# A change to a kernel

A Trainium2 kernel in raw Bass. Each change is traced through the code before it is run; then its result is given, and at the end why.

## The inputs

From the reference program:

~~~python
D_MODEL = 2048
BATCH = 1
SEQ = 512
DEPTH = 2
GRID_W = 64
HEAD_DIM = 128
A_HEADS = 8
A_KV_HEADS = 2
B_HEADS = 4
B_Q_LORA = 512
B_KV_LORA = 256
B_NOPE = 128
B_ROPE = 64
B_V = 128
C_HEADS = 4
WIN_ROWS = 8
WIN_COLS = 16
D_MIX = A_HEADS * HEAD_DIM + B_HEADS * B_V + C_HEADS * HEAD_DIM
Q_BLOCK = 128
ROPE_THETA = 10000.0
NORM_EPS = 1e-6
IN_SPLITS = (
    A_HEADS * HEAD_DIM,
    A_KV_HEADS * HEAD_DIM,
    A_KV_HEADS * HEAD_DIM,
    A_HEADS * HEAD_DIM,
    B_Q_LORA,
    B_KV_LORA,
    B_ROPE,
    B_HEADS * B_V,
    C_HEADS * HEAD_DIM,
    C_HEADS * HEAD_DIM,
    C_HEADS * HEAD_DIM,
    C_HEADS * HEAD_DIM,
)
D_IN = sum(IN_SPLITS)
D_MIX_2 = D_MODEL
EPS = 1e-6
SWA_HEAD_DIM = 64
SWA_HEADS = D_MIX_2 // 2 // SWA_HEAD_DIM
SWA_KV_HEADS = 4
SWA_GROUP = SWA_HEADS // SWA_KV_HEADS
SWA_WIDTH = SWA_HEADS * SWA_HEAD_DIM
SWA_KV_WIDTH = SWA_KV_HEADS * SWA_HEAD_DIM
WINDOW = 128
ROT_DIM = SWA_HEAD_DIM // 4
ROPE_THETA_2 = 500000.0
SG_GROUPS = 8
def setup_inputs(seed=0):
    out = dict(first_inputs(seed))
    for name, value in second_inputs(seed + 1).items():
        if name != "x":
            out[name + "_2"] = value
    return out
def setup_inputs(seed=0):
    import zlib
    import numpy as np
    out = dict(_drawn_inputs(seed))
    spreads = {}
    factors = {'b_mod_2': 4.894,
     'g_post_2': 4.7,
     'swa_sinks_2': 37.338,
     'sg_b_2': 4.845,
     'sg_ln_g_2': 8.0,
     'sg_ln_b_2': 47.18,
     'gla_b_gate_2': 6.691,
     'gla_norm_g_2': 5.774}
    for name, (base, spread) in spreads.items():
        noise = np.random.default_rng([zlib.crc32(name.encode()), seed]).standard_normal(out[name].shape)
        drawn = base * np.exp(spread * noise) if base else spread * noise
        out[name] = __import__('jax').numpy.asarray(drawn.astype(out[name].dtype))
    for name, factor in factors.items():
        out[name] = (out[name] * factor).astype(out[name].dtype)
    return out
~~~

## The kernel

This version passes the check below. Parts that the changes do not touch are left out, as marked.

~~~python
from contextlib import ExitStack
import numpy as np
import concourse.bass as bass
from concourse import mybir
F32 = mybir.dt.float32
F32R = mybir.dt.float32r
I32 = mybir.dt.int32
ALU = mybir.AluOpType
ACT = mybir.ActivationFunctionType
AX = mybir.AxisListType
P = 128
SEQ = 512
TT = SEQ // P
DM = 2048
KC = DM // P
PW = 512
# ... lines 17 to 23 left out
HD = 128
A_H, A_KV, B_H, C_H = 8, 2, 4, 4
B_Q, B_KV, B_NOPE, B_ROPE, B_V = 512, 256, 128, 64, 128
GRID_W = 64
DIN1 = 5952
A_Q0, B_CQ0, B_CKV0, B_G0, C_Q0 = 0, 2560, 3072, 3392, 3904
B_CKV_W = B_KV + B_ROPE
LEAD = 2
DVE_LINKS1, DVE_LINKS2 = 301, 293
SC_A, SC_B, SC_C = HD ** -0.5, (B_NOPE + B_ROPE) ** -0.5, HD ** -0.5
Y_B, Y_C = 1024, 1536
# ... lines 35 to 39 left out
S_H, S_KV, S_D, ROT = 16, 4, 64, 16
S_SC = S_D ** -0.5
SG_G, SG_C = 8, 64
G_H, G_DK, G_DV, G_RANK, CHUNK = 4, 64, 128, 16, 64
PAIRS = S_H // 2 * TT
LEVELS = 6
# ... lines 46 to 49 left out
    def __init__(self, sem, per, credit=0):
        self.sem, self.per, self.credit = sem, per, credit
        self.made = 0
    def at(self, blk, l, n):
        return l * self.per[blk] + (self.credit + n + (2 * self.per[0] if blk else 0))
# ... lines 55 to 61 left out
    row, col = t // GRID_W, t % GRID_W
# ... lines 63 to 91 left out
        half = CHUNK >> (n + 1)
# ... lines 93 to 101 left out
def build(nc, io, only_first=False):
    with ExitStack() as ctx:
# ... lines 104 to 108 left out
        def sb(name, shape, dt=F32, at=None):
# ... lines 110 to 130 left out
        ident = sb("ident", [P, P])
# ... lines 132 to 135 left out
        cols = sb("cols", [P, 96])
# ... lines 137 to 165 left out
        PP, ZQ, ZT, ZK, ZV = 0, 4096, 8192, 10240, 12288
        def view(first, *shape, of=zone):
            size = int(np.prod(shape))
            names = "abcd"[:len(shape)]
            v = of[:, first:first + size]
            if len(shape) == 1:
                return v
            return v.rearrange(f"p ({' '.join(names)}) -> p {' '.join(names)}",
                               **{n: s for n, s in zip(names, shape)})
# ... lines 175 to 179 left out
        bank = [ctx.enter_context(nc.psum_tensor(f"bank{i}", [P, 512], F32)) for i in range(8)]
        LIN, JOB, OUTB, SCORE, TURN = bank[0:4], bank[0:2], bank[6:8], bank[4:6], bank[2:4]
        G_SUM, G_TURN = bank[2:4], bank[6:8]
# ... lines 183 to 191 stand in the diff
        x_dram = io["out"].rearrange("o (t p) d -> p (o t) d", p=P)
        x_in = io["x"].rearrange("o (t p) d -> p (o t) d", p=P)
        def sem(name):
            return ctx.enter_context(nc.semaphore(name))
        def count(name, per1, per2=None, credit=0):
            return Count(sem(name), (per1, per1 if per2 is None else per2), credit)
# ... lines 198 to 209 left out
        lin_done = count("lin_done", NP * TT, NP2 * TT, credit=1)
        lin_free = [count(f"lin_free{t}", NP, NP2, credit=1) for t in range(TT)]
# ... lines 212 to 221 stand in the diff
        turn_done = count("turn_done", UNITS, PAIRS, credit=4)
        pt_done = count("pt_done", UNITS, PAIRS, credit=2)
        pv_done = count("pv_done", UNITS, PAIRS, credit=4)
        fin_done = count("fin_done", UNITS, PAIRS, credit=2)
        sq_done = count("sq_done", TT + TT * NOUT, TT + TT * NOUT)
        tanh_done = count("tanh_done", 16, 16)
        prep = count("prep", 12, 18, credit=2 * TT)
        XR_READY, A_READY, BTM_READY, QPE_READY = 0, 1, 2, 3
# ... lines 230 to 234 left out
        S_READY, LA_READY, SG_READY, QC_READY, Y_READY = 8, 9, 10, 11, 13
# ... lines 236 to 265 left out
        mod_ev = count("mod_ev", NIN, 0, credit=1)
# ... lines 267 to 269 left out
        def apart(eng):
            if eng not in aside:
                aside[eng] = sem(f"aside{len(aside)}")
            eng.sem_inc(aside[eng], 1)
        block = ctx.enter_context(nc.Block())
        qT_c, kT_c, v_c = view(ZT, C_H, SEQ), view(ZK, C_H, SEQ), view(ZV, TT, PW)
        g_c = view(ZQ, C_H, GM, GRID_W)
        q_a, kv_a = view(ZQ, TT, A_H * HD), view(ZV, TT, 2 * A_KV * HD)
        qT_a, kT_a = view(ZT, 4, SEQ), view(ZK, A_KV, SEQ)
        cq_b, ckv_b = view(ZQ, TT, B_Q), view(ZV, TT, B_CKV_W)
# ... lines 280 to 282 left out
        cqT, ckvT = view(0, 4, SEQ, of=late), view(2048, 2, SEQ, of=late)
# ... lines 284 to 292 left out
        def ring_free(p, j):
            if j == RH - 1:
                return lin_done, p * TT
            return w_used, p * (ND - 1) + (j - RH + 1 if j >= RH else j - RH + 2)
# ... lines 297 to 309 stand in the diff
                    v=lambda h, kt: kv_a[:, kt, (A_KV + h // 4) * HD:(A_KV + h // 4 + 1) * HD], y=0, j0=9)
        BR_B = dict(name="B", first=48, heads=B_H, scores=scores_b, v=lambda h, kt: v_b[:, kt, h * HD:(h + 1) * HD],
                    y=Y_B, j0=19)
        def turn_job(srcs, width, dst, scale=1.0):
            return ("turn", srcs, width, dst, scale)
        def mm_job(groups, n, dst, scale=1.0):
# ... lines 316 to 330 stand in the diff
        JOBS_B2 = [mm_job([(cqT[:, r, tok(t)], wuq_h[:, r, :, B_NOPE:]) for r in range(4)], B_H * B_ROPE,
                          qpe[:, t, :], SC_B) for t in range(TT)] + \
                  [mm_job([(wuq_h[:, r, h, 0:B_NOPE], cqT[:, r, :]) for r in range(4)], SEQ, None, SC_B)
                   for h in range(B_H)] + \
                  [mm_job([(wukv_h[:, r, h, 0:B_NOPE], ckvT[:, r, :]) for r in range(2)], SEQ, None)
                   for h in range(B_H)] + \
                  [mm_job([(ckvT[:, r, tok(t)], wukv_h[:, r, :, B_NOPE:]) for r in range(2)], SEQ, v_b[:, t, :])
# ... lines 338 to 344 stand in the diff
        def by_pairs(ap):
            return ap.rearrange("p (r g d) -> p g r d", r=4, g=2)
        def keys_of(n):
            return [n] if n == 0 else [n - 1, n]
        qT_p, kT_p = view(ZT, 4, SEQ), view(ZK, 2, SEQ)
        probs_p, probsT_p = view(PP, 3, 2, 2 * P + 4), view(PP + 2048, 4, SEQ)
        SINK = 2 * P
# ... lines 352 to 361 stand in the diff
        gelu_tmp = view(ZT, TT * PW)
        qk_g, vv_g = view(ZV, TT, 2, G_H * G_DK), view(ZK, TT, G_H * G_DV)
        gate_w, gate_b, gla_g = view(PP + 3136, 256), view(PP + 3392, 256), view(PP + 3648, G_DV)
# ... lines 365 to 378 left out
        J_CG, J_GATE, J_SGT, J_SG = 11, 12, 14, 16
# ... lines 380 to 517 left out
        def _(pe):
            def panel(blk, l, p, width=PW, src=None, n0=0, row=None, between=None, finished=0):
                if src is not None:
                    for k in range(4):
                        turns(blk, l, n0, k, src)
                for j in range(ND):
                    pe.wait_ge(lo_done.sem, lo_done.at(blk, l, p * ND + j + 1))
                    for a in range(2):
                        k = 2 * j + a
                        hi_w, lo_w = whi[:, j % RH, a, 0:width], wlo[:, j % RH, a, 0:width]
                        if src is not None:
                            pe.wait_ge(xp_free.sem, xp_free.at(blk, l, n0 + k + 1))
                            if k + 4 < KC:
                                turns(blk, l, n0, k + 4, src)
                        for t in range(TT):
                            if k == 0:
                                pe.wait_ge(lin_free[t].sem, lin_free[t].at(blk, l, p))
                            out = LIN[t][:, 0:width]
                            hi_x, lo_x = act_hi[:, k, tok(t)], act_lo[:, k, tok(t)]
                            pe.matmul(out, hi_x, lo_w, start=(k == 0), stop=False)
                            pe.matmul(out, hi_x, hi_w, start=False, stop=False)
                            mm = pe.matmul(out, lo_x, hi_w, start=False, stop=(k == KC - 1))
                            if k == KC - 1:
                                mm.then_inc(lin_done.sem, 1)
                    if j < ND - 1:
                        mm.then_inc(w_used.sem, 1)
                    if j == 0 and row is not None:
                        mod_row_sum(l, row, finished)
                    if between:
                        between(j)
            def turns(blk, l, n0, k, src):
# ... lines 549 to 552 left out
                if blk == 0 and n0 == 0 and k % (KC // 2) == 0:
                    pe.wait_ge(prep.sem, prep.at(0, l, (2 * k // KC - 1) * TT))
                if src is xs and k % (KC // 2) == 0:
                    pe.wait_ge(prep.sem, prep.at(blk, l, XS_READY + (2 * k // KC + 1) * TT))
# ... lines 557 to 560 left out
            def job(blk, l, n, jb):
                kind, parts, width, dst, scale = jb
                pe.wait_ge(job_ev.sem, job_ev.at(blk, l, n + 1 - 2))
# ... lines 564 to 574 stand in the diff
                pe.wait_ge(exp_done.sem, exp_done.at(blk, l, u + 1 - 2))
                parts = br["scores"](i // 4, i % 4)
                for r, (lhs, rhs) in enumerate(parts):
                    mm = pe.matmul(SCORE[u % 2][:, 0:P * len(range(TT))], lhs, rhs, start=(r == 0),
                                   stop=(r == len(parts) - 1))
                mm.then_inc(score_done.sem, 1)
            def turn(blk, l, br, i):
# ... lines 582 to 584 left out
                for kt in range(len(range(TT))):
                    mm = pe.transpose(TURN[u % 2][:, tok(kt)], probs[:, u % 4, tok(kt)], ident[:, :])
                mm.then_inc(turn_done.sem, 1)
            def pv(blk, l, br, i):
# ... lines 589 to 591 left out
                tiles = range(TT)
                for n, kt in enumerate(tiles):
# ... lines 594 to 606 stand in the diff
                        pv(blk, l, br, i - 3)
            def mod_row_sum(l, p, finished=0):
                pe.wait_ge(fin_done.sem, fin_done.at(0, l, finished))
                pe.wait_ge(mod_used.sem, mod_used.at(0, l, (p + 1) * KC))
                pe.wait_ge(mod_ev.sem, mod_ev.at(0, l, p))
                pe.matmul(MSUM[0:1, :], ones[:, 0:1], macc[:, :], start=True, stop=True).then_inc(mod_sum.sem, 1)
            def banks_free(l, panels, blk=0):
                for t in range(TT):
                    pe.wait_ge(lin_free[t].sem, lin_free[t].at(blk, l, panels))
# ... lines 616 to 622 left out
            pe.transpose(JOB[0][:, 0:KC], rows_c[0:KC, :], ident[0:KC, 0:KC]).then_inc(boot_pe, 1)
            pe.wait_ge(boot_dve, 1)
            with pe.Fori(0, 2) as l:
                pe.wait_ge(small_in.sem, small_in.at(0, l, 48))
                pe.wait_ge(lin_free[0].sem, lin_free[0].at(0, l, 0))
                job(0, l, 0, turn_job([rows[0:KC + 6, :]], P, None))
                pe.wait_ge(job_ev.sem, job_ev.at(0, l, 1))
                for t in range(TT):
                    pe.wait_ge(boot_x[t], 16)
# ... lines 632 to 664 stand in the diff
                n = BR_B["j0"]
                for jb in JOBS_B1:
                    job(0, l, n, jb)
# ... lines 668 to 673 stand in the diff
                pe.wait_ge(prep.sem, prep.at(0, l, QPE_READY + 1))
                for jb in JOBS_B3:
                    job(0, l, n, jb)
                    n += 1
                pe.wait_ge(job_ev.sem, job_ev.at(0, l, n))
# ... lines 679 to 685 left out
            def pair_job(l, n):
                x, c, _ = turned_pair(n)
# ... lines 688 to 694 stand in the diff
                ks = keys_of(n)
                w = P * len(ks)
# ... lines 697 to 703 stand in the diff
                nk = len(keys_of(i % 4))
                pe.wait_ge(exp_done.sem, exp_done.at(1, l, i + 1))
                pe.wait_ge(pt_done.sem, pt_done.at(1, l, i))
                for e in range(2):
                    for x in range(nk):
                        c = SINK - (nk - x) * P
                        mm = pe.transpose(PAIR_TURN[:, tok(e * nk + x)], probs_p[:, i % 3, e, c:c + P], ident[:, :])
                mm.then_inc(turn_done.sem, 1)
            def pair_pv(l, i):
# ... lines 713 to 715 left out
                for e, h in enumerate(pair_heads(i // 4)):
                    v = (S_KV + h // 4) * S_D
                    c = e * S_D
                    for x, kt in enumerate(ks):
                        mm = pe.matmul(PAIR_OUT[i % 2][:, c:c + S_D], probsT_p[:, i % 4, tok(e * len(ks) + x)], kv_s[:, kt, v:v + S_D],
# ... lines 721 to 736 stand in the diff
                        pair_pv(l, i - 3)
                pe.wait_ge(fin_done.sem, fin_done.at(1, l, PAIRS))
            def ajob(l, n, parts):
                pe.wait_ge(ajob_ev.sem, ajob_ev.at(1, l, n + 1 - 2))
                for lhs, rhs, c, w in parts:
                    mm = pe.matmul(G_SUM[n % 2][:, c:c + w], lhs, rhs, start=True, stop=True)
                mm.then_inc(ajob_done.sem, 1)
            def decay_sums(l, n, level, pr):
                ajob(l, n, [(gsum[:, level, :], la[:, 2 * pr + i, :], i * 256, 256) for i in range(2)])
            def level_turns(l, g, level, t):
# ... lines 747 to 751 left out
                for w in range(2):
                    for hp in range(2):
                        src = qk_g[:, t, w, tok(hp)] if level == LEVELS else qke[:, s % 2, t % 2, w, tok(hp)]
                        mm = pe.transpose(G_TURN[g % 2][:, tok(2 * w + hp)], src, ident[:, :])
# ... lines 756 to 808 left out
            def gla(l):
# ... lines 810 to 847 left out
                for t in range(TT):
                    apart(pe)
                    for hp in range(2):
# ... lines 851 to 853 left out
                        for half in range(2):
                            for e in range(2):
                                mm = pe.matmul(bank[2 * t + e][half * CHUNK:(half + 1) * CHUNK, tok(hp)],
                                               qcT[e * G_DK:(e + 1) * G_DK, t, hp, half * CHUNK:(half + 1) * CHUNK],
                                               state[e * G_DK:(e + 1) * G_DK, 2 * t + half, hp, :], start=False, stop=True)
                    mm.then_inc(go_done.sem, 1)
                pe.wait_ge(go_free.sem, go_free.at(1, l, 2 * TT))
            with pe.Fori(0, 2) as l:
                pe.wait_ge(small_in.sem, small_in.at(1, l, 96))
                pe.wait_ge(lin_free[0].sem, lin_free[0].at(1, l, 0))
                job(1, l, 0, turn_job([rows[0:88, :]], P, None))
# ... lines 865 to 874 stand in the diff
                panel(1, l, 8, between=lambda j: gate_sums(l) if j == 4 else None)
                panel(1, l, 9)
                panel(1, l, 10, between=lambda j: spatial(l, j))
# ... lines 878 to 884 left out
        def _(act):
# ... lines 886 to 891 left out
            def panel(blk, l, p, take, width=PW, after=True, next_width=PW, between=None, turned=None, row=None):
                if turned:
                    for k in range(2 * LEAD):
                        turned(k)
                for j in range(LEAD, ND):
                    split_hi(blk, l, p, j, width)
                    if turned:
                        turned(2 * j)
                        turned(2 * j + 1)
                    if between:
                        between(j)
                if after:
                    for j in range(LEAD):
                        split_hi(blk, l, p + 1, j, next_width)
                if row is not None:
                    mod_row_out(l, row)
                if take:
                    take(l, p)
# ... lines 910 to 999 left out
            def attention(blk, l, br):
                n = 4 * br["heads"]
                for i in range(n + 2):
                    if i >= 2:
                        take_turn(blk, l, br, i - 2)
                    if i < n:
                        exp(blk, l, br, i)
# ... lines 1007 to 1043 left out
            act.activation(ctmp[:, :], JOB[0][:, 0:KC], ACT.Tanh, scale=0.5).then_inc(boot_act, 1)
            for t in range(TT):
                act.dma_start(Y[:, t, :], x_in[:, t, :]).then_inc(boot_x[t], 16)
            with act.Fori(0, 2) as l:
                for j in range(LEAD):
                    split_hi(0, l, 0, j)
                act.wait_ge(job_ev.sem, job_ev.at(0, l, 1))
                in_panel(l, 0, take_copy(lambda t, p: view(0, TT, PW)[:, t, :]), turned=turned_then_saved(l),
                         between=squares_between(l))
                in_panel(l, 1, take_copy(lambda t, p: view(2048, TT, PW)[:, t, :]), row=0)
                in_panel(l, 2, take_copy(lambda t, p: v_c[:, t, :]), row=1)
                in_panel(l, 3, take_tanh(), row=2)
                attention(0, l, BR_C)
                with act.Fori(4, 6) as p:
                    in_panel(l, p, take_copy(lambda t, p: zone[:, bass.ds(ZQ + t * 1024 + (p - 4) * PW, PW)]), row=p - 1)
                in_panel(l, 6, take_copy(lambda t, p: kv_a[:, t, :]), row=5)
                in_panel(l, 7, take_tanh(), row=6)
                in_panel(l, 8, take_tanh())
                attention(0, l, BR_A)
# ... lines 1063 to 1068 stand in the diff
                for h in range(B_H):
                    job_high(l, B_KN + h, knT_hi[:, h, :])
# ... lines 1071 to 1176 left out
        def _(dve):
# ... lines 1178 to 1198 left out
            def panel(blk, l, p, take, width=PW, after=True, next_width=PW, between=None, turned=None, mod=None):
                if turned:
                    for k in range(2 * LEAD):
                        turned(k)
                for j in range(LEAD, ND):
                    split_lo(blk, l, p, j, width)
                    if turned:
                        turned(2 * j)
                        turned(2 * j + 1)
                    if between:
                        between(j)
                    if mod is not None:
                        mod_pair(l, mod, j - LEAD)
                for j in range(LEAD):
                    if after:
                        split_lo(blk, l, p + 1, j, next_width)
                    if mod is not None:
                        mod_pair(l, mod, ND - LEAD + j)
                if take:
                    take(l, p)
# ... lines 1219 to 1235 left out
            def take_gate(ycol, n, blk=0):
                def go(l, p):
                    for t in range(TT):
                        dve.wait_ge(tanh_done.sem, tanh_done.at(blk, l, n(p) * TT + t + 1))
                        dve.scalar_tensor_tensor(out=Y[:, t, bass.ds(ycol(p), PW)], in0=tanh_tmp[:, t % 2, :], scalar=1.0,
                                                 in1=LIN[t][:, :], op0=ALU.add, op1=ALU.mult)\
                           .then_inc(lin_free[t].sem, 1)
                return go
# ... lines 1244 to 1283 left out
                return go
            def take_job(blk, l, n, jb):
# ... lines 1286 to 1294 stand in the diff
                    dve.tensor_scalar(dst, src, scale, None, ALU.mult).then_inc(job_ev.sem, 1)
            def job_low(l, n, m, dst, high, rows, scale=1.0):
                dve.wait_ge(b_hi.sem, b_hi.at(0, l, m + 1))
                src = JOB[n % 2][rows, :]
                if scale == 1.0:
                    dve.tensor_tensor(dst, src, high.bitcast(F32), ALU.subtract).then_inc(job_ev.sem, 1)
                else:
                    dve.scalar_tensor_tensor(out=dst, in0=src, scalar=scale, in1=high.bitcast(F32), op0=ALU.mult,
                                             op1=ALU.subtract).then_inc(job_ev.sem, 1)
# ... lines 1304 to 1318 left out
            def finish(blk, l, br, i):
# ... lines 1320 to 1325 left out
                dve.tensor_tensor(ri[:, u % 4, 0:1], ri[:, u % 4, 1:2], xr[:, 0, t:t + 1], ALU.mult).then_inc(dve_link.next(), 1)
                dve.wait_ge(dve_link.sem, dve_link.now(blk, l))
# ... lines 1328 to 1340 stand in the diff
                panel(blk, l, p, None, after=after, between=between, turned=turned, mod=mod)
                for t in range(TT):
                    dve.wait_ge(sq_done.sem, sq_done.at(blk, l, TT + (p - NINS[blk]) * TT + t + 1))
                    dve.tensor_tensor(Y[:, t, bass.ds((p - NINS[blk]) * PW, PW)], LIN[t][:, :],
                                      zone[:, bass.ds(ZT + (p - NINS[blk]) * PW, PW)], ALU.mult).then_inc(lin_free[t].sem, 1)
            def residual_half(c):
                cs = slice(c * DM // 2, (c + 1) * DM // 2)
                for t in range(TT):
                    dve.scalar_tensor_tensor(out=Y[:, t, cs], in0=Y[:, t, cs], scalar=rs[:, t:t + 1], in1=xs[:, t, cs],
                                             op0=ALU.mult, op1=ALU.add).then_inc(prep.sem, 1)
# ... lines 1351 to 1437 left out
            def a_between2(l):
                def go(j):
                    if j < 5:
                        a_rope(l, j - 1)
                return go
# ... lines 1443 to 1476 left out
            for l in range(2):
# ... lines 1478 to 1481 left out
                dve.wait_ge(job_ev.sem, job_ev.at(0, l, 1))
                def mask_bias(j):
                    if j == 4:
                        dve.wait_ge(g_in.sem, g_in.at(0, l, 32))
                        g = view(ZQ, C_H * GM, GRID_W)
                        dve.scalar_tensor_tensor(out=g, in0=g, scalar=-1.0, in1=over(gmask[:, :], C_H * GM),
                                                 op0=ALU.mult, op1=ALU.subtract).then_inc(dve_link.next(), 1)
                panel(0, l, 0, take_copy(lambda t, p: view(0, TT, PW)[:, t, :]), turned=turned_with_rest(l), between=root_between(l), mod=0)
# ... lines 1490 to 1512 stand in the diff
                n = BR_B["j0"]
                every = slice(0, P)
                def rotated(t):
                    dve.wait_ge(job_ev.sem, job_ev.at(0, l, BR_B["j0"] + len(JOBS_B1) + t + 1))
# ... lines 1517 to 1520 left out
                    if t == TT - 1:
                        done.then_inc(prep.sem, 1)
# ... lines 1523 to 1529 stand in the diff
                n += 1
                for jb in JOBS_B2[0:TT]:
                    take_job(0, l, n, jb)
# ... lines 1533 to 1583 left out
                return go
            def pair_job(l, n):
# ... lines 1586 to 1594 stand in the diff
                for e, h in enumerate(pair_heads(i // 4)):
                    s = PAIR_SCORE[i % 2][e]
                    if n < 2:
                        dve.tensor_copy(s[:, SINK:SINK + 1], sinks[:, h:h + 1]).then_inc(dve_link.next(), 1)
# ... lines 1599 to 1602 left out
            def pair_finish(l, i):
# ... lines 1604 to 1607 left out
                for e, h in enumerate(pair_heads(i // 4)):
# ... lines 1609 to 1612 left out
                    if e == 0:
                        ins.then_inc(dve_link.next(), 1)
# ... lines 1615 to 1627 stand in the diff
                for t in range(TT):
                    dve.wait_ge(lin_free[t].sem, lin_free[t].at(1, l, 3))
# ... lines 1630 to 1839 left out
            with dve.Fori(0, 2) as l:
# ... lines 1841 to 1846 left out
                dve.tensor_scalar(bias_c[:, :], cols[:, 80:88], 0.5, None, ALU.mult).then_inc(dve_link.next(), 1)
# ... lines 1848 to 1853 left out
                panel(1, l, 0, take_queries(0), turned=turned_mod(l))
                panel(1, l, 1, take_queries(1), between=angles(l))
# ... lines 1856 to 1863 stand in the diff
                swa(l)
                panel(1, l, 7, take_copy(lambda t, p: u_g[:, t, :], blk=1))
                panel(1, l, 8, take_copy(lambda t, p: v_g[:, t, :], blk=1), between=gates_between(l))
                panel(1, l, 9, take_copy(lambda t, p: view(ZV, TT, PW)[:, t, :], blk=1), between=gelu_between(l))
                panel(1, l, 10, take_copy(lambda t, p: vv_g[:, t, :], blk=1), between=norm_between(l))
                for t in range(TT):
                    dve.wait_ge(lin_free[t].sem, lin_free[t].at(1, l, NIN2))
# ... lines 1871 to 1927 left out
def kernel(**inputs):
# ... lines 1929 to 1936 left out
    io = {name: nc.dram_tensor(f"in_{name}", a.shape, mybir.dt.from_np(a.dtype), kind="ExternalInput").ap()
          for name, a in arrays.items()}
    io["out"] = nc.dram_tensor("out_0", (1, SEQ, DM), F32, kind="ExternalOutput").ap()
# ... lines 1940 to 1942 left out
~~~

## The check

Each version is built for the chip and then run in the instruction-level simulator with its race detector on. The run must end, and the outputs must be finite and agree with the reference within bounds. A version can fail by a data race, a semaphore race, a deadlock, NaN or inf, wrong values, a read of memory that it has not written, or a refusal by the build. The simulator fills memory that was never written with NaN and refuses most reads of bytes that still belong to an earlier tile.

## Change 1, to the kernel above

~~~diff
--- before.py
+++ after.py
@@ -183,9 +183,10 @@
         PAST = [bank[0:2], bank[6:8]]
         LEVEL = [bank[4:6], bank[0:2]]
         XP = bank[4:8]
-        PAIR_SCORE, PAIR_TURN, PAIR_OUT, PAIR_JOB = [bank[2:4], bank[4:6]], bank[6], [bank[7], bank[1]], bank[0]
+        PAIR_SCORE, PAIR_TURN, PAIR_OUT, PAIR_JOB = [bank[4:6], bank[6:8]], bank[2], [bank[3], bank[1]], bank[0]
         MSUM = bank[7]
         SIDE = bank[4:6]
+        EARLY = bank[4:7]
         rpb_dram = nc.dram_tensor("rpb_pad", (2 * C_H * RPB_R, RPB_P), F32, kind="Internal").ap()
         g_dram = nc.dram_tensor("rpb_tiles", (2, P, C_H, GM, GRID_W), F32, kind="Internal").ap()
         mod_dram = nc.dram_tensor("mod_rows", (2, 3 * DM), F32, kind="Internal").ap()
@@ -212,10 +213,12 @@
         xp_done = count("xp_done", 2 * KC)
         xp_hi = count("xp_hi", 2 * KC)
         xp_free = count("xp_free", 2 * KC, credit=4)
-        J1, J2 = 46, 29
+        J1, J2 = 43, 29
         job_done = count("job_done", J1, J2)
         job_ev = count("job_ev", J1, J2, credit=2)
         b_hi = count("b_hi", 1 + 3 * B_H, 0)
+        cq_turned = count("cq_turned", 3, 0)
+        cq_out = count("cq_out", 3, 0)
         score_done = count("score_done", UNITS, PAIRS)
         max_done = count("max_done", UNITS, 2 * PAIRS)
         exp_done = count("exp_done", UNITS, PAIRS, credit=2)
@@ -297,13 +300,17 @@
         def tok(t):
             return slice(t * P, (t + 1) * P)
         def scores_c(h, t):
-            return [(qT_c[:, h, tok(t)], kT_c[:, h, :])]
+            return [(qT_c[:, (h + 2) % 4, tok(t)], kT_c[:, h, :])]
         def scores_a(h, t):
-            return [(qT_a[:, h % 4, tok(t)], kT_a[:, h // 4, :])]
+            return [(qT_a[:, (h + 2) % 4, tok(t)], kT_a[:, h // 4, :])]
         def scores_b(h, t):
             return [(qnT_lo[:, h, tok(t)], knT_hi[:, h, :]), (qnT_hi[:, h, tok(t)], knT_lo[:, h, :]),
                     (qnT_hi[:, h, tok(t)], knT_hi[:, h, :]), (qpT_hl[:, h, tok(t)], kpT_hi),
                     (qpT_hl[0:B_ROPE, h, tok(t)], kpT_lo)]
+        C_EARLY, A_EARLY, P_EARLY = C_H + 2, A_KV + 1, 4
+        def job_bank(n):
+            side = 1 <= n < 1 + C_EARLY or 9 <= n < 9 + A_EARLY
+            return (SIDE if side else JOB)[n % 2]
         BR_C = dict(name="C", first=0, heads=C_H, scores=scores_c, v=lambda h, kt: v_c[:, kt, h * HD:(h + 1) * HD],
                     y=Y_C, j0=1)
         BR_A = dict(name="A", first=16, heads=A_H, scores=scores_a,
@@ -316,15 +323,15 @@
             return ("mm", groups, n, dst, scale)
         JOBS_C = [turn_job([view(PP + 2048, TT, PW)[:, t, h * HD:(h + 1) * HD] for t in range(TT)], P, kT_c[:, h, :])
                   for h in range(C_H)] + \
-                 [turn_job([view(PP, TT, PW)[:, t, h * HD:(h + 1) * HD] for t in range(TT)], P, qT_c[:, h, :], -SC_C)
+                 [turn_job([view(PP, TT, PW)[:, t, h * HD:(h + 1) * HD] for t in range(TT)], P, qT_c[:, (h + 2) % 4, :], -SC_C)
                   for h in range(C_H)]
         JOBS_AK = [turn_job([kv_a[:, t, h * HD:(h + 1) * HD] for t in range(TT)], P, kT_a[:, h, :]) for h in range(A_KV)]
-        JOBS_AQ = [turn_job([q_a[:, t, h * HD:(h + 1) * HD] for t in range(TT)], P, qT_a[:, h % 4, :]) for h in range(A_H)]
+        JOBS_AQ = [turn_job([q_a[:, t, h * HD:(h + 1) * HD] for t in range(TT)], P, qT_a[:, (h + 2) % 4, :]) for h in range(A_H)]
         B_QC, B_KC = KC, KC + 4
         wuq_h = wuq.rearrange("p k (h e) -> p k h e", h=B_H)
         wukv_h = wukv.rearrange("p k (h e) -> p k h e", h=B_H)
         JOBS_B1 = [turn_job([cq_b[:, t, tok(r)] for t in range(TT)], P, cqT[:, r, :], cols[:, B_QC + r:B_QC + r + 1])
-                   for r in range(4)] + \
+                   for r in range(3, 4)] + \
                   [turn_job([ckv_b[:, t, tok(r)] for t in range(TT)], P, ckvT[:, r, :], cols[:, B_KC + r:B_KC + r + 1])
                    for r in range(2)] + \
                   [turn_job([kpe_two[:, t, :, :].rearrange("p a d -> p (a d)") for t in range(TT)], P, None)]
@@ -338,7 +345,7 @@
                    for t in range(TT)]
         JOBS_B3 = [turn_job([qpe_two[:, t, h, :, :].rearrange("p a d -> p (a d)") for t in range(TT)], P, None)
                    for h in range(B_H)]
-        B_KP = BR_B["j0"] + 6
+        B_KP = BR_B["j0"] + 3
         B_QN, B_KN, B_QP = B_KP + 1 + TT, B_KP + 1 + TT + B_H, B_KP + 1 + TT + 2 * B_H + TT
         assert 1 + len(JOBS_C + JOBS_AK + JOBS_AQ + JOBS_B1 + JOBS_B2 + JOBS_B3) == J1
         q_s, kv_s = view(ZQ, TT, S_H * S_D), view(ZV, TT, 2 * S_KV * S_D)
@@ -352,10 +359,12 @@
         J_KT, J_QT = 1, 3
         def pair_heads(hp):
             return 8 * (hp // 4) + hp % 4, 8 * (hp // 4) + 4 + hp % 4
+        def pair_bank(n):
+            return SIDE[n % 2] if n < J_KT + P_EARLY else PAIR_JOB
         def turned_pair(n):
             if n < J_QT:
                 return kv_s, n - J_KT, kT_p[:, n - J_KT, :]
-            return q_s, n - J_QT, qT_p[:, (n - J_QT) % 4, :]
+            return q_s, n - J_QT, qT_p[:, (n - J_QT + 2) % 4, :]
         u_g, v_g = view(ZQ, TT, PW), view(ZQ + 2048, TT, PW)
         sg_wt, sg_wT = view(PP, SG_G, P), view(PP + 1024, SG_G, P)
         ln_g, ln_b = view(PP + 2048, PW), view(PP + 2560, PW)
@@ -564,11 +573,11 @@
                 apart(pe)
                 if kind == "turn":
                     for t, src in enumerate(parts):
-                        mm = pe.transpose(JOB[n % 2][0:width, t * src.shape[0]:(t + 1) * src.shape[0]], src,
+                        mm = pe.transpose(job_bank(n)[0:width, t * src.shape[0]:(t + 1) * src.shape[0]], src,
                                           ident[0:src.shape[0], 0:src.shape[0]])
                 else:
                     for r, (lhs, rhs) in enumerate(parts):
-                        mm = pe.matmul(JOB[n % 2][0:lhs.shape[-1], 0:width], lhs, rhs, start=(r == 0), stop=(r == len(parts) - 1))
+                        mm = pe.matmul(job_bank(n)[0:lhs.shape[-1], 0:width], lhs, rhs, start=(r == 0), stop=(r == len(parts) - 1))
                 mm.then_inc(job_done.sem, 1)
             def score(blk, l, br, i):
                 u = br["first"] + i
@@ -594,13 +603,17 @@
                     mm = pe.matmul(OUTB[u % 2][:, 0:HD], probsT[:, u % 4, tok(n)], br["v"](i // 4, kt),
                                    start=(n == 0), stop=(n == len(tiles) - 1))
                 mm.then_inc(pv_done.sem, 1)
-            def attention(blk, l, br, early=None):
+            def attention(blk, l, br, turned=None, more=None, opened=None):
                 n = 4 * br["heads"]
                 for i in range(n + 3):
-                    if early and i % 4 == 0 and i < n:
-                        early(i // 4)
+                    if turned and i % 4 == 0 and i < n:
+                        turned(i // 4)
                     if i < n:
                         score(blk, l, br, i)
+                    if i == 1 and opened:
+                        opened()
+                    if more and i % 4 == 1 and i < n:
+                        more(i // 4)
                     if 2 <= i < n + 2:
                         turn(blk, l, br, i - 2)
                     if i >= 3:
@@ -632,33 +645,55 @@
                 pe.wait_ge(mod_ev.sem, mod_ev.at(0, l, 0))
                 panel(0, l, 0, src=Y)
                 apart(pe)
-                with pe.Fori(1, 4) as p:
+                with pe.Fori(1, 3) as p:
                     panel(0, l, p, row=p - 1)
-                banks_free(l, 4)
-                pe.wait_ge(mod_ev.sem, mod_ev.at(0, l, 3))
-                for n, jb in enumerate(JOBS_C):
-                    job(0, l, BR_C["j0"] + n, jb)
-                pe.wait_ge(job_ev.sem, job_ev.at(0, l, BR_C["j0"] + 8))
-                attention(0, l, BR_C)
+                j0 = BR_C["j0"]
+                def turns_c(j):
+                    if 1 <= j <= C_EARLY:
+                        job(0, l, j0 + j - 1, JOBS_C[j - 1])
+                panel(0, l, 3, row=2, between=turns_c)
+                def opened_c():
+                    banks_free(l, 4)
+                    pe.wait_ge(mod_ev.sem, mod_ev.at(0, l, 3))
+                def turned_c(h):
+                    pe.wait_ge(job_ev.sem, job_ev.at(0, l, j0 + (C_EARLY if h == 0 else C_H + h + 1)))
+                def more_c(h):
+                    if h + 2 < C_H:
+                        job(0, l, j0 + C_EARLY + h, JOBS_C[C_EARLY + h])
+                attention(0, l, BR_C, turned_c, more_c, opened_c)
                 apart(pe)
                 panel(0, l, 4, row=3, finished=16)
                 with pe.Fori(5, 8) as p:
                     panel(0, l, p, row=p - 1)
-                panel(0, l, 8)
-                banks_free(l, 9)
-                pe.wait_ge(mod_ev.sem, mod_ev.at(0, l, 7))
-                pe.wait_ge(prep.sem, prep.at(0, l, A_READY + 1))
-                j0 = BR_A["j0"]
-                for n, jb in enumerate(JOBS_AK + JOBS_AQ[0:1]):
-                    job(0, l, j0 + n, jb)
-                def next_queries(h):
+                i0 = BR_A["j0"]
+                def turns_a(j):
+                    if j == 5:
+                        pe.wait_ge(prep.sem, prep.at(0, l, A_READY + 1))
+                        job(0, l, i0, JOBS_AK[0])
+                        job(0, l, i0 + 1, JOBS_AK[1])
+                    if j == 6:
+                        job(0, l, i0 + 2, JOBS_AQ[0])
+                panel(0, l, 8, between=turns_a)
+                def opened_a():
+                    banks_free(l, 9)
+                    pe.wait_ge(mod_ev.sem, mod_ev.at(0, l, 7))
+                def turned_a(h):
+                    pe.wait_ge(job_ev.sem, job_ev.at(0, l, i0 + 3 + h))
+                def more_a(h):
                     if h + 1 < A_H:
-                        job(0, l, j0 + 3 + h, JOBS_AQ[h + 1])
-                    pe.wait_ge(job_ev.sem, job_ev.at(0, l, j0 + 3 + h))
-                attention(0, l, BR_A, next_queries)
+                        job(0, l, i0 + 3 + h, JOBS_AQ[h + 1])
+                attention(0, l, BR_A, turned_a, more_a, opened_a)
                 panel(0, l, 9)
                 panel(0, l, 10, B_CKV_W, row=7, finished=48)
-                panel(0, l, 11, row=8)
+                def turns_b(j):
+                    if j == 6:
+                        pe.wait_ge(prep.sem, prep.at(0, l, BTM_READY + 1))
+                        for r in range(3):
+                            apart(pe)
+                            for t in range(TT):
+                                mm = pe.transpose(EARLY[r][:, tok(t)], cq_b[:, t, tok(r)], ident[:, :])
+                            mm.then_inc(cq_turned.sem, 1)
+                panel(0, l, 11, row=8, between=turns_b)
                 banks_free(l, NIN)
                 pe.wait_ge(mod_ev.sem, mod_ev.at(0, l, 9))
                 pe.wait_ge(prep.sem, prep.at(0, l, BTM_READY + 1))
@@ -668,6 +703,7 @@
                     n += 1
                 pe.wait_ge(b_in.sem, b_in.at(0, l, 48))
                 pe.wait_ge(job_ev.sem, job_ev.at(0, l, n))
+                pe.wait_ge(cq_out.sem, cq_out.at(0, l, 3))
                 for jb in JOBS_B2:
                     job(0, l, n, jb)
                     n += 1
@@ -688,7 +724,7 @@
                 pe.wait_ge(job_ev.sem, job_ev.at(1, l, n))
                 apart(pe)
                 for t in range(TT):
-                    mm = pe.transpose(PAIR_JOB[:, tok(t)], x[:, t, tok(c)], ident[:, :])
+                    mm = pe.transpose(pair_bank(n)[:, tok(t)], x[:, t, tok(c)], ident[:, :])
                 mm.then_inc(job_done.sem, 1)
             def pair_score(l, i):
                 hp, n = i // 4, i % 4
@@ -697,7 +733,7 @@
                 pe.wait_ge(exp_done.sem, exp_done.at(1, l, i + 1 - 2))
                 for e in range(2):
                     half = slice(e * S_D, (e + 1) * S_D)
-                    mm = pe.matmul(PAIR_SCORE[i % 2][e][:, SINK - w:SINK], qT_p[half, hp % 4, tok(n)],
+                    mm = pe.matmul(PAIR_SCORE[i % 2][e][:, SINK - w:SINK], qT_p[half, (hp + 2) % 4, tok(n)],
                                    kT_p[half, hp // 4, ks[0] * P:(ks[-1] + 1) * P], start=True, stop=True)
                 mm.then_inc(score_done.sem, 1)
             def pair_turn(l, i):
@@ -721,16 +757,18 @@
                                        start=(x == 0), stop=(x == len(ks) - 1))
                 mm.then_inc(pv_done.sem, 1)
             def swa(l):
-                for n in range(J_KT, J_QT + 1):
-                    pair_job(l, n)
                 for i in range(PAIRS + 3):
-                    if i % 4 == 0 and i < PAIRS:
-                        hp = i // 4
-                        if hp + 1 < S_H // 2:
-                            pair_job(l, J_QT + hp + 1)
+                    hp = i // 4
+                    if i == 0:
+                        pe.wait_ge(job_ev.sem, job_ev.at(1, l, J_KT + P_EARLY))
+                    elif i % 4 == 0 and i < PAIRS:
                         pe.wait_ge(job_ev.sem, job_ev.at(1, l, J_QT + hp + 1))
                     if i < PAIRS:
                         pair_score(l, i)
+                    if i == 1:
+                        banks_free(l, 7, 1)
+                    if i % 4 == 2 and hp + 2 < S_H // 2:
+                        pair_job(l, J_QT + hp + 2)
                     if 2 <= i < PAIRS + 2:
                         pair_turn(l, i - 2)
                     if i >= 3:
@@ -865,10 +903,14 @@
                 pe.wait_ge(job_ev.sem, job_ev.at(1, l, 1))
                 panel(1, l, 0, src=xs)
                 apart(pe)
-                with pe.Fori(1, 7) as p:
+                with pe.Fori(1, 6) as p:
                     panel(1, l, p)
-                banks_free(l, 7, 1)
-                pe.wait_ge(prep.sem, prep.at(1, l, S_READY + 1))
+                def turns_p(j):
+                    if j == 2:
+                        pe.wait_ge(prep.sem, prep.at(1, l, S_READY + 1))
+                    if 2 <= j < 2 + P_EARLY:
+                        pair_job(l, J_KT + j - 2)
+                panel(1, l, 6, between=turns_p)
                 swa(l)
                 apart(pe)
                 panel(1, l, 7, between=lambda j: rank_sums(l, j))
@@ -1063,6 +1105,12 @@
                 in_panel(l, 9, take_copy(lambda t, p: cq_b[:, t, :]), next_width=B_CKV_W)
                 in_panel(l, 10, take_copy(lambda t, p: ckv_b[:, t, :], B_CKV_W), width=B_CKV_W, row=7)
                 in_panel(l, 11, take_tanh(), row=8)
+                for t in range(TT):
+                    act.wait_ge(lin_done.sem, lin_done.at(0, l, 11 * TT + t + 1))
+                for r in range(3):
+                    act.wait_ge(cq_turned.sem, cq_turned.at(0, l, r + 1))
+                    act.activation(cqT[:, r, :], EARLY[r][:, :], ACT.Copy, scale=cols[:, B_QC + r:B_QC + r + 1])\
+                       .then_inc(cq_out.sem, 1)
                 job_high(l, B_KP, kpT_hi)
                 for h in range(B_H):
                     job_high(l, B_QN + h, qnT_hi[:, h, :], SC_B)
@@ -1286,9 +1334,9 @@
                 kind, parts, width, dst, scale = jb
                 dve.wait_ge(job_done.sem, job_done.at(blk, l, n + 1))
                 if kind == "turn":
-                    src = JOB[n % 2][0:width, 0:sum(s.shape[0] for s in parts)]
+                    src = job_bank(n)[0:width, 0:sum(s.shape[0] for s in parts)]
                 else:
-                    src = JOB[n % 2][:, 0:width]
+                    src = job_bank(n)[:, 0:width]
                 if isinstance(scale, float) and scale == 1.0:
                     dve.tensor_copy(dst, src).then_inc(job_ev.sem, 1)
                 else:
@@ -1328,13 +1376,13 @@
                 y = Y[:, t, br["y"] + h * dv:br["y"] + (h + 1) * dv]
                 dve.scalar_tensor_tensor(out=y, in0=OUTB[u % 2][:, 0:dv], scalar=ri[:, u % 4, 0:1], in1=y,
                                          op0=ALU.mult, op1=ALU.mult).then_inc(fin_done.sem, 1)
-            def attention(blk, l, br, early=None):
+            def attention(blk, l, br, more=None):
                 n = 4 * br["heads"]
                 for i in range(n + 3):
-                    if early and i % 4 == 0 and i < n:
-                        early(i // 4)
                     if i < n:
                         row_max(blk, l, br, i)
+                    if more and i % 4 == 1 and i < n:
+                        more(i // 4)
                     if i >= 3:
                         finish(blk, l, br, i - 3)
             def out_panel(blk, l, p, after, between=None, turned=None, mod=None):
@@ -1490,23 +1538,36 @@
                 panel(0, l, 1, take_copy(lambda t, p: view(2048, TT, PW)[:, t, :]), mod=1)
                 panel(0, l, 2, take_copy(lambda t, p: v_c[:, t, :]), between=mask_bias, mod=2)
                 dve.wait_ge(x_saved.sem, x_saved.at(0, l, 16 * TT))
-                panel(0, l, 3, take_gate(lambda p: Y_C, lambda p: 0), mod=3)
-                for n, jb in enumerate(JOBS_C):
-                    take_job(0, l, BR_C["j0"] + n, jb)
+                j0 = BR_C["j0"]
+                def turned_c(j):
+                    if j == LEAD:
+                        take_job(0, l, j0, JOBS_C[0])
+                    if 0 <= j - 1 < C_EARLY:
+                        take_job(0, l, j0 + j - 1, JOBS_C[j - 1])
+                def more_c(h):
+                    if h + 2 < C_H:
+                        take_job(0, l, j0 + C_EARLY + h, JOBS_C[C_EARLY + h])
+                panel(0, l, 3, take_gate(lambda p: Y_C, lambda p: 0), between=turned_c, mod=3)
                 dve.wait_ge(dve_link.sem, dve_link.now(0, l))
-                attention(0, l, BR_C)
+                attention(0, l, BR_C, more_c)
                 with dve.Fori(4, 6) as p:
                     panel(0, l, p, take_copy(lambda t, p: zone[:, bass.ds(ZQ + t * 1024 + (p - 4) * PW, PW)]), mod=p)
                 panel(0, l, 6, take_copy(lambda t, p: kv_a[:, t, :]), mod=6)
                 panel(0, l, 7, take_gate(lambda p: 0, lambda p: 1), between=a_between1(l))
-                panel(0, l, 8, take_gate(lambda p: PW, lambda p: 2), between=a_between2(l))
-                j0 = BR_A["j0"]
-                for n, jb in enumerate(JOBS_AK + JOBS_AQ[0:1]):
-                    take_job(0, l, j0 + n, jb)
-                def next_queries(h):
+                i0 = BR_A["j0"]
+                rotated_a = a_between2(l)
+                def turned_a(j):
+                    rotated_a(j)
+                    if j == 6:
+                        take_job(0, l, i0, JOBS_AK[0])
+                        take_job(0, l, i0 + 1, JOBS_AK[1])
+                    if j == 7:
+                        take_job(0, l, i0 + 2, JOBS_AQ[0])
+                def more_a(h):
                     if h + 1 < A_H:
-                        take_job(0, l, j0 + 3 + h, JOBS_AQ[h + 1])
-                attention(0, l, BR_A, next_queries)
+                        take_job(0, l, i0 + 3 + h, JOBS_AQ[h + 1])
+                panel(0, l, 8, take_gate(lambda p: PW, lambda p: 2), between=turned_a)
+                attention(0, l, BR_A, more_a)
                 panel(0, l, 9, take_copy(lambda t, p: cq_b[:, t, :]), next_width=B_CKV_W, mod=7)
                 panel(0, l, 10, take_copy(lambda t, p: ckv_b[:, t, :], B_CKV_W), width=B_CKV_W, mod=8)
                 panel(0, l, 11, take_gate(lambda p: Y_B, lambda p: 3), between=b_between(l))
@@ -1523,7 +1584,7 @@
                     else:
                         done.then_inc(dve_link.next(), 1)
                         dve.wait_ge(dve_link.sem, dve_link.now(0, l))
-                for jb in JOBS_B1[0:6]:
+                for jb in JOBS_B1[0:3]:
                     take_job(0, l, n, jb)
                     n += 1
                 job_low(l, B_KP, 0, kpT_lo, kpT_hi[0:B_ROPE, :], slice(0, B_ROPE))
@@ -1586,9 +1647,9 @@
                 _, _, dst = turned_pair(n)
                 dve.wait_ge(job_done.sem, job_done.at(1, l, n + 1))
                 if n < J_QT:
-                    dve.tensor_copy(dst, PAIR_JOB[:, :]).then_inc(job_ev.sem, 1)
+                    dve.tensor_copy(dst, pair_bank(n)[:, :]).then_inc(job_ev.sem, 1)
                 else:
-                    dve.tensor_scalar(dst, PAIR_JOB[:, :], -S_SC, None, ALU.mult).then_inc(job_ev.sem, 1)
+                    dve.tensor_scalar(dst, pair_bank(n)[:, :], -S_SC, None, ALU.mult).then_inc(job_ev.sem, 1)
             def pair_max(l, i):
                 n, w = i % 4, P * len(keys_of(i % 4))
                 dve.wait_ge(score_done.sem, score_done.at(1, l, i + 1))
@@ -1615,13 +1676,11 @@
                     else:
                         ins.then_inc(fin_done.sem, 1)
             def swa(l):
-                for n in range(J_KT, J_QT + 1):
-                    pair_job(l, n)
                 for i in range(PAIRS + 3):
-                    if i % 4 == 0 and i // 4 + 1 < S_H // 2:
-                        pair_job(l, J_QT + i // 4 + 1)
                     if i < PAIRS:
                         pair_max(l, i)
+                    if i % 4 == 2 and i // 4 + 2 < S_H // 2:
+                        pair_job(l, J_QT + i // 4 + 2)
                     if i >= 3:
                         pair_finish(l, i - 3)
             def swa_rope(l):
@@ -1856,8 +1915,12 @@
                 panel(1, l, 2, take_copy(lambda t, p: kv_s[:, t, :], blk=1), between=rank_low(l))
                 dve.wait_ge(x_saved.sem, x_saved.at(1, l, 16 * TT))
                 panel(1, l, 3, take_gate(lambda p: 0, lambda p: 0, 1), between=lambda j: swa_rope(l) if j == 4 else None)
-                with dve.Fori(4, 7) as p:
+                with dve.Fori(4, 6) as p:
                     panel(1, l, p, take_gate(lambda p: (p - 3) * PW, lambda p: p - 3, 1))
+                def turned_p(j):
+                    if 3 <= j < 3 + P_EARLY:
+                        pair_job(l, J_KT + j - 3)
+                panel(1, l, 6, take_gate(lambda p: (p - 3) * PW, lambda p: p - 3, 1), between=turned_p)
                 dve.wait_ge(sink_in.sem, sink_in.at(1, l, 16))
                 dve.tensor_scalar(sinks[:, :], sinks[:, :], -1.0, None, ALU.mult).then_inc(dve_link.next(), 1)
                 dve.wait_ge(dve_link.sem, dve_link.now(1, l))
~~~

### Trace

1. Hunks in order.
 - Banks: `PAIR_SCORE` becomes 4,5/6,7, `PAIR_TURN` 2, `PAIR_OUT` 3/1, and `EARLY` is 4..6.
 - Counts: `J1` goes 46 to 43; `cq_turned` and `cq_out` are new.
 - `scores_c/a` and the q jobs move to slot `(h + 2) % 4`. `job_bank` sends jobs 1..6 and 9..11 to `SIDE`.
 - `JOBS_B1` keeps r=3 only; `B_KP` is j0+3.
 - Pairs: `pair_bank`, and q slots shift by 2.
 - PE: jobs move inside panels 3, 8, 11 (block 0) and 6 (block 1). `attention` gains `turned`, `more`, `opened`; `swa` is re-timed.
 - ACT: three scaled copies from `EARLY` to `cqT`.
 - DVE: matching `take_job` and `pair_job` placements.

2. Job count: 1 + 8 + 2 + 8 + 4 + 16 + 4 = 43, which equals J1. B starts at 19, with r=3 as 19, ckv 20 and 21, kpe 22 = `B_KP`. `B_QN` = 27 follows the four qpe jobs 23..26. Indices agree.

3. Does DVE take job 1 twice in panel 3? Its loop starts at j=2: `if j == LEAD` takes job 1 and the second `if` takes job 2. j=3..6 take 3..6, and j=7 takes none because 6 < 6 is false. PE issues 1..6 after j=1..6. Job 3 needs job 1 evacuated; DVE does that at j=2 after `split_lo`, whose data PE needs only for its own j=2. PE's `w_used` increment precedes `between`, so no cycle appears.

4. Panel 8: PE issues 9 and 10 after j=5, 11 after j=6. DVE takes 9 and 10 at j=6, 11 at j=7. Rope tile 3 runs at DVE j=4, before PE's wait for `A_READY` could block. Job 11 waits for job 9's evacuation, reachable after `split_lo(6)`. Closed.

5. Banks 4 and 5 against `SCORE`: `turned_c(0)` waits at(7), so jobs 1..6 are read before score(0). `turned_a(0)` waits at(12), covering 9..11. Earlier score reads are behind `finished=16`. For `opened`: scores 0 and 1 use banks 4 and 5, while banks 0..3 are first touched by job 7 and turn(0), after `banks_free`. Bank 7 is first written by pv at i=4, after the `mod_ev` wait. Closed.

6. Panel 11: `EARLY` is banks 4..6 and `MSUM` is 7, so they are disjoint. Attention A is over by `finished=48` in panel 10. ACT waits `cq_turned` r+1, reads another bank than PE writes, and PE waits `cq_out` 3 before `JOBS_B2`. ACT reads PSUM legally, with a [P,1] scale. The added `lin_done` waits cover PE's panel 11 reads before `late` is written. Where `b_between` raises `BTM_READY` is left out.

7. `swa`: PE issues pair jobs 1..4 after j=2..5, DVE takes them at j=3..6. Job 4 needs job 3, taken at j=5. Score(0) waits at(5), so `SIDE` is read first. Jobs 5..10 follow at i=2,6,..,22 on both engines. i=8 waits at(6), which is job 5. The job for pair m=hp+2 writes slot hp%4, last used by pair hp-2. Closed.

8. Slots of qT_c: heads 0 and 1 go to slots 2 and 3, early. Heads 2 and 3 (jobs 7 and 8) go to slots 0 and 1 during attention. `turned_c(2)` waits at(8), `turned_c(3)` at(9). The destinations are ordered.

9. Do the sources of jobs 7 and 8 survive that long? They are `view(PP, TT, PW)[:, t, h*HD:...]`, h=2 and 3: floats t*512+256..384 and t*512+384..512 of the zone, t=0..3. Before the change, PE waited `BR_C["j0"] + 8` before attention, so all eight sources were consumed before the first exp. That wait is now at(7).

10. Who writes PP during attention? `probs[:, u % 4, tok(kt)]` is four slots of 512 floats, filled by ACT's `exp`. Its definition is left out, possibly in the five lines directly after `view`. Printed evidence points at PP: block 1's `probs_p, probsT_p = view(PP, 3, 2, 2 * P + 4), view(PP + 2048, 4, SEQ)` puts the same roles there, with three slots of 520 floats fitting below 2048. Branch A leaves exactly PP..PP+4096 unused by q_a (ZQ), qT_a (ZT), kT_a (ZK) and kv_a (ZV). Block 0's probs as `view(PP, 4, SEQ)` fits all of that. This is an inference, not a printed line.

11. Under that layout, follow the schedule. PE i=0 issues score(0); ACT exp(0) writes PP 0..512. PE i=1 issues score(1), then job 7, which reads PP 256..384 (head 2, t=0). Job 7 waits job_ev at(6), `lin_free` and `mod_ev`, none of which hold exp(0). ACT's attention hunk gained no wait on jobs. Read and write are unordered.

12. Job 8 comes at i=5. PE has by then passed score(5), which waits exp_done for units up to 3. Units 0..3 have filled slots 0..3 = PP 0..2048, the whole q source. Head 3's queries would be probabilities. So wrong values would follow too, but the unordered pair of step 11 occurs earlier.

13. Does branch A repeat this? Its late jobs read `q_a` in ZQ, apart from PP. Block 1's late pair jobs read `q_s` in ZQ. Both close.

14. Weighing: the bank moves, job counts and waits close. The exposed place is the wait weakened from all eight C jobs to six while `exp` already writes probabilities. With probs in PP, the race detector meets ACT's write of slot 0 against PE's transpose of head 2's queries first. If probs lie elsewhere, nothing else found fails, and the riskiest access is ACT's `cqT` write, closed by the `lin_done` waits and `cq_out`. The forecast is a data race, tempered by the unseen definition.

Verdict before the run: it fails with a data race (chance of passing: 38 in 100).

### Result

The version failed with a data race.

~~~text
RaceCondition: Single-core race (core 0)
WRITE(zone_56) without proper synchronization with prior op READ(zone_56) which is PE instruction #864, but this WRITE is only synchronized with PE instructions through #862.
Prior Instruction I-2669 :  PE Matmult out=[dt.float32@bank1_set:[[512, 128], [1, 128]]] in=[dt.float32@ident_60_set:[[128, 128], [1, 128]], dt.float32@zone_56_set+256:[[14336, 128], [1, 128]]] start_tensor_calc=True stop_tensor_calc=True is_transpose=True tile_size=(128, 128) tile_position=(0, 0) 
Current Instruction I-10461 : ACT Activation wait:S[turn_done]>=R[Activation_tmp_10127] out=[dt.float32@zone_56_set:[[14336, 128], [1, 512]], dt.float32@sm_74_set:[[4, 128], [1, 1]]] in=[dt.float32@bank4_set:[[512, 128], [1, 512]], dt.float32@nmx_73_set+1:[[8, 128], [1, 1]], -1, 0] func=ActivationFunctionType.Exp  update:S[exp_done]++1
~~~

## Trying a fix

Steps 9 to 12 found it. `zone_56` +256 into `bank1` is job 7's transpose (PE instruction #864, head 2, t=0). ACT's `Exp` I-10461 writes zone 0..512, slot 0, ordered only through #862. Job 8 is exposed likewise. Both transposes must precede the first exp.

~~~diff
--- before.py
+++ after.py
@@ -659,6 +659,7 @@
                     pe.wait_ge(job_ev.sem, job_ev.at(0, l, j0 + (C_EARLY if h == 0 else C_H + h + 1)))
                 def more_c(h):
-                    if h + 2 < C_H:
-                        job(0, l, j0 + C_EARLY + h, JOBS_C[C_EARLY + h])
+                    if h == 0:
+                        for n in range(C_EARLY, len(JOBS_C)):
+                            job(0, l, j0 + n, JOBS_C[n])
                 attention(0, l, BR_C, turned_c, more_c, opened_c)
                 apart(pe)
@@ -1096,4 +1097,5 @@
                 in_panel(l, 2, take_copy(lambda t, p: v_c[:, t, :]), row=1)
                 in_panel(l, 3, take_tanh(), row=2)
+                act.wait_ge(job_done.sem, job_done.at(0, l, BR_C["j0"] + len(JOBS_C)))
                 attention(0, l, BR_C)
                 with act.Fori(4, 6) as p:
~~~

ACT's wait for nine finished jobs puts every exp of branch C after both late transposes. PE issues them after score(1) and `banks_free`; job 8 uses bank 0 and needs only jobs 0 to 6 evacuated, which DVE does in panel 3, so no cycle forms. DVE still takes job 8 at i=5, before `turned_c(3)`. No count changes. The main risk is a second fault hidden later, in panel 8, panel 11 or `swa`, where buffers are left out. Chance of passing: 66 in 100.

The patched version passed the check.

The pass confirms that ordering both late transposes before ACT's first exp of branch C removes the reported race, with nothing behind it that the check sees; the patched version was not run on a chip. One detail of the try is wrong: DVE evacuates job 0 before panel 0, and only jobs 1 to 6 in panel 3; the order it argues for holds. It cures the fault without excess order: slot 0 also covers head 3's floats 384..512 of tile 0. Given up is exp(0) running before jobs 7 and 8 are done, and the spread of job 8. Branch A and `swa` need no such wait, since their late jobs read ZQ.

## Why change 1 failed

A score's completion orders an exp only after PE work issued before that score; transposes issued later, whose sources the exp overwrites, need a wait that covers them. Before the change, PE's wait ahead of score(0) supplied this.

The Trainium skill's overview says engines run in parallel and synchronize only through semaphores, so a chip is exposed. With consecutive 512-float slots (likely, layout left out), job 8 is always harmed.

The trace in hindsight. The forecast was right, and by the right cause: steps 9 to 11 decided it.

Step 10's "leaves exactly PP..PP+4096 unused" is false: `kT_a` ends at 10240 + 1024 = 11264 and `kv_a` starts at 12288, so 1024 more floats are free. Step 11's "ACT's attention hunk gained no wait" is false: the ACT `attention` has no hunk; the fact that no wait was added holds.

The placement of `probs` in PP was an inference from left-out lines; the message settles slot 0 at zone offset 0. Step 12's other three slots stay likely. Steps 4 and 6 also lean on left-out lines for `A_READY` and `BTM_READY`; the patched version's pass shows no fault there.

To carry over. When transposes or any other reads are deferred past a wait that used to cover all of them, check who next overwrites their sources, not only when their destinations are ready: here another engine's exp reused the space with no wait on the deferred reads.
